# A change to a kernel

A Trainium2 kernel in raw Bass. Each change is traced through the code before it is run; then its result is given, and at the end why.

## The inputs

From the reference program:

~~~python
D_MODEL = 1024
BATCH = 1
SEQ = 512
DEPTH = 2
DEC_BATCH = 8
DEC_SEQ = 1
PAST_LEN = 4096
PAGE_SIZE = 128
N_MIXERS = 2
N_S5 = (DEPTH + 1) // 2
N_HG = DEPTH // 2
S5_GROUP = 16
S5_GROUPS = D_MODEL // S5_GROUP
S5_STATE = 64
S5_DT_MIN = 0.001
S5_DT_MAX = 0.1
HG_DK = 128
HG_HEADS = D_MODEL // HG_DK
HG_DV = D_MODEL // HG_HEADS
HG_WIDTH = HG_HEADS * HG_DK
HG_CHUNK = 64
N_MEM = 256
MEM_HEADS = 4
MEM_HD = D_MODEL // MEM_HEADS
FFN_DIM = 2816
EPS = 1e-6
kernel_name = "hybrid_s5_hgrn2_macaron_memxattn_step"
~~~

The reference program's inputs, by name, type and shape:

~~~text
x_prompt: float32 [1, 512, 1024]
x_sample: float32 [8, 1, 1024]
mem_prompt: float32 [1, 256, 1024]
state_s5_re: float32 [1, 8, 64, 64]
state_s5_im: float32 [1, 8, 64, 64]
state_hgrn: float32 [1, 8, 8, 128, 128]
cache_mem_k: float32 [2, 8, 256, 4, 256]
cache_mem_v: float32 [2, 8, 256, 4, 256]
ffn1_norm: float32 [2, 1024]
ffn1_w_in: float32 [2, 1024, 5632]
ffn1_w_out: float32 [2, 2816, 1024]
mix_norm: float32 [2, 1024]
xattn_norm: float32 [2, 1024]
mem_norm: float32 [2, 1024]
xattn_w_q: float32 [2, 1024, 1024]
xattn_w_kv: float32 [2, 1024, 2048]
xattn_w_o: float32 [2, 1024, 1024]
ffn2_norm: float32 [2, 1024]
ffn2_w_in: float32 [2, 1024, 5632]
ffn2_w_out: float32 [2, 2816, 1024]
s5_a_re: float32 [1, 64, 64]
s5_a_im: float32 [1, 64, 64]
s5_log_dt: float32 [1, 64]
s5_b_re: float32 [1, 64, 64, 16]
s5_b_im: float32 [1, 64, 64, 16]
s5_c_re: float32 [1, 64, 16, 64]
s5_c_im: float32 [1, 64, 16, 64]
s5_d: float32 [1, 64, 16]
s5_w_glu: float32 [1, 1024, 2048]
hg_w_in: float32 [1, 1024, 4096]
hg_lb_logits: float32 [2, 1024]
hg_norm: float32 [1, 128]
hg_w_out: float32 [1, 1024, 1024]
final_norm: float32 [1024]
~~~

## The kernel

This version passes the check below. Parts that the changes do not touch are left out, as marked.

~~~python
import math
import numpy as np
import concourse.bass as bass
from concourse import mybir
F32 = mybir.dt.float32
F32R = mybir.dt.float32r
I32 = mybir.dt.int32
ALU = mybir.AluOpType
ACT = mybir.ActivationFunctionType
AX = mybir.AxisListType
P = 128
D = 1024
KD = D // P
SEQ = 512
NS = 8
NT = SEQ + NS
HT = NT // 2
DEPTH = 2
FFN = 2816
FH = FFN // P // 2
NM = 256
MH = 4
EPS = 1e-6
SG, SC, SP_, CS = 64, 16, 64, 8
NJ = SG // 2
NC = SEQ // CS
CB = 8
UC = NC + 2 * NS
YC = NC + NS
# ... lines 30 to 33 left out
V_FFN1, V_MIX, V_XA, V_MEM, V_FFN2, V_FIN, V_D, V_LB, V_HG = 0, 16, 32, 48, 64, 80, 88, 96, 112
# ... lines 35 to 37 left out
        self.eng, self.sem, self.n, self.off = eng, sem, 0, 0
    def link(self, ins):
        ins.then_inc(self.sem, 1)
        self.n += 1
        self.eng.wait_ge(self.sem, self.off + self.n)
# ... lines 43 to 49 left out
BLOCKS = [("ffn1", 0), ("s5", 0), ("xattn", 0), ("ffn2", 0), ("ffn1", 1), ("hgrn", 1), ("xattn", 1), ("ffn2", 1)]
GAIN_ROW = {"ffn1": V_FFN1, "s5": V_MIX, "hgrn": V_MIX, "xattn": V_XA, "ffn2": V_FFN2}
class Groups:
    def __init__(self, groups, filled, emptied, banks=4):
        self.groups, self.filled, self.emptied, self.banks = groups, filled, emptied, banks
# ... lines 55 to 60 left out
    def all_emptied(self, eng, q):
        for owner, semaphore in self.emptied.items():
            if self.before(q, owner):
                eng.wait_ge(semaphore, self.before(q, owner))
    def emptied_of(self, eng, what, a):
        q = self.at(what, a)
        eng.wait_ge(self.emptied[self.groups[q][2]], self.before(q + 1, self.groups[q][2]))
    def first(self, what):
        return next(q for q, g in enumerate(self.groups) if g[0] == what)
    def at(self, what, a):
        return next(q for q, g in enumerate(self.groups) if g[:2] == (what, a))
# ... lines 72 to 88 left out
def trunk_kernel(nc, i_, o_):
    ST = streams()
    first_pair, at_pair = {}, 0
    for name, layer, pairs, _ in ST:
        first_pair[name, layer] = at_pair
        at_pair += pairs
    ALL_PAIRS = at_pair
    NORM_ROW = [GAIN_ROW[b] + KD * l for b, l in BLOCKS] + [V_FIN]
# ... lines 97 to 101 left out
    def at(name, shape, dtype, offset):
        return nc.alloc_sbuf_tensor_at(name, shape, dtype, offset=offset)
    base = (nc.sbuf_base + 63) // 64 * 64
    TILE = NT * 4
# ... lines 106 to 108 left out
    o_al = off; off += KD * TILE
# ... lines 110 to 113 left out
    o_hid = off; off += 2 * FH * TILE
    o_small = off; off += 16640
    o_s0 = off; off += 33536
# ... lines 117 to 119 left out
    xT = at("xT", [P, KD, NT], F32, o_x)
# ... lines 121 to 125 left out
    h_hi = at("h_hi", [P, FH, NT], F32R, o_hid)
    h_lo = at("h_lo", [P, FH, NT], F32R, o_hid + FH * TILE)
    s = o_small
# ... lines 129 to 135 stand in the diff
    t1 = at("t1", [P, NT], F32, s); s += TILE
    t2 = at("t2", [P, NT], F32, s); s += TILE
    t3 = at("t3", [P, NT], F32, s); s += TILE
    t4 = at("t4", [P, NT], F32, s); s += TILE
    sqt = at("sqt", [P, NT], F32, s); s += TILE
    acc = at("acc", [P, NT], F32, s); s += TILE
# ... lines 142 to 155 left out
    m_hi = [at(f"m_hi{l}", [P, KD, NM], F32R, (o_kv + 16384, o_s0)[l]) for l in range(DEPTH)]
    m_lo = [at(f"m_lo{l}", [P, KD, NM], F32R, (o_kv + 24576, o_s0 + 8192)[l]) for l in range(DEPTH)]
# ... lines 158 to 160 left out
    kv_raws, kv_his, kv_los = (raw, kvr1), (w_hi, kvh1), (w_lo, kvl1)
# ... lines 162 to 226 left out
    c = o_s0
    bRaw = at("bRaw", [P, 2, NJ, SC], F32, c); c += 4096
    cRaw = at("cRaw", [P, 2, 8, P], F32, c); c += 8192
# ... lines 230 to 235 stand in the diff
    ldrow = at("ldrow", [96, 2], F32, c + 512); c += 4096
    bZ = at("bZ", [P, 2, NJ, 2, SC], F32, c)
    bTmp = at("bTmp", [P, NJ * SC], F32, c); c += 8192
# ... lines 239 to 249 left out
    hfin = at("hfin", [P, 2, NJ], F32, c); c += 256
    lam1 = at("lam1", [P, 2, NJ], F32, c); c += 256
# ... lines 252 to 261 stand in the diff
    wCS = [at(f"wCS{e}", [P, NJ, NC], F32, (o_s0 + 12288, o_s0)[e]) for e in range(2)]
    wTmp = at("wTmp", [P, NJ, NC // 2], F32, o_s0 + 8192)
    rot = nc.dram_tensor("rot", (2, 2, P, NJ // 2 * NC), F32, kind="Internal").ap()
    sTF = [at(f"sTF{h}", [P, 4, 2, 4, P], F32, o_kv + (16384, 0)[h]) for h in range(2)]
# ... lines 266 to 271 stand in the diff
    s5_g = nc.dram_tensor("s5_g", (NJ, P, 256), F32, kind="Internal").ap()
    s5_t = nc.dram_tensor("s5_t", (P, SG, 256), F32, kind="Internal").ap()
# ... lines 274 to 277 left out
    mis = nc.alloc_psum_tensor("mis", [P, 4, 512], F32)
    def lslot(j, n=NT):
        return lin[:, j, :, 0:HT] if n == NT else lin[:, j, 0, 0:n]
    def two(ap):
        return ap.rearrange("p (a b) -> p a b", a=2)
# ... lines 283 to 286 left out
    def sem(name):
        return nc.alloc_semaphore(name)
# ... lines 289 to 293 left out
    chunk_done = sem("chunk_done")
    used = [sem("used0"), sem("used1")]
    a_hi_done = sem("a_hi_done")
    a_lo_done = sem("a_lo_done")
    squares_done = sem("squares_done")
    sums_done = sem("sums_done")
    root_done = sem("root_done")
# ... lines 301 to 303 left out
    dve_step, act_step, pool_step = sem("dve_step"), sem("act_step"), sem("pool_step")
    f_out = sem("f_out")
# ... lines 306 to 313 stand in the diff
    s5p_fill, s5p_void = sem("s5p_fill"), {"dve": sem("s5p_void_dve"), "act": sem("s5p_void_act")}
    s5_fill, s5_void = sem("s5_fill"), {"dve": sem("s5_void_dve"), "act": sem("s5_void_act")}
# ... lines 316 to 318 left out
    s5_z, s5_scanned, s5_fin = sem("s5_z"), sem("s5_scanned"), sem("s5_fin")
# ... lines 320 to 334 left out
    vec_tr, vec_done = sem("vec_tr"), sem("vec_done")
# ... lines 336 to 341 left out
    kv_hi, kv_lo, kv_mm, kv_ev = sem("kv_hi"), sem("kv_lo"), sem("kv_mm"), sem("kv_ev")
# ... lines 343 to 393 left out
        return sum(per.get(s_[0], 0) for s_ in ST[:n])
# ... lines 395 to 421 left out
    made = [("Q", 0, "act")]
# ... lines 423 to 435 left out
    XA_SCALE = 1.0 / math.sqrt(D // MH)
    made = []
# ... lines 438 to 458 left out
    made = [("m", q, "dve") for q in range(4)]
# ... lines 460 to 466 left out
    S5P = Groups(made, s5p_fill, s5p_void, banks=4)
    MEM_NORM = {("ffn1_in0", 0, 4 + v // 2, v % 2): v for v in range(3)}
    MEM_SPLIT = {("ffn1_in0", 0, 5 + (v + 1) // 2, (v + 1) % 2): (v // 4, KD // 4 * (v % 4)) for v in range(8)}
# ... lines 470 to 490 stand in the diff
    for q, (what, a, _) in enumerate(made):
        S5_ORDER.append(("group", q))
        if q + 1 == S5G.after("FU"):
            S5_ORDER += [("kv", c) for c in KV_AFTER[None]]
        if what == "Y" and a[1] == 1:
# ... lines 496 to 507 stand in the diff
        return dst, bank[0:YC, :].rearrange("n (j t c) -> n t j c", j=4, t=CS)
# ... lines 509 to 511 left out
    s5_norm = next((r for r, (b, l) in enumerate(BLOCKS) if b == "s5"), None)
# ... lines 513 to 535 left out
    with block:
        @block.sync
        def _(sp):
# ... lines 539 to 585 left out
            def kv_memory(l):
                if l:
                    sp.wait_ge(chunk_done, 2 * first_pair["ffn2_in0", 0])
                else:
                    sp.wait_ge(s5_fill, S5G.at("FU", 7) + 1)
# ... lines 591 to 593 left out
            def kv_load(l, c):
                e, v = c % 2, KV * l + c
                if c >= 2:
                    sp.wait_ge(kv_lo, v - 1)
                elif l == 0:
                    sp.wait_ge(lo_ready, 2 * first_pair["glu", 0] - 1 + c)
                sp.dma_start(kv_raws[l][:, e, 0:KD, :], kv_column(l, c)).then_inc(kv_raw[e], 16)
            def s5_tables_in(q):
                sp.dma_start(sTab[q % 3][:].rearrange("p v (g n) -> p (v g) n", g=2), s5_t[:, 4 * q:4 * q + 4, 0:P])\
                    .then_inc(s5_tab_in[q % 3], 16)
                sp.dma_start(sTabG[q % 3][:], s5_g[2 * q:2 * q + 2].rearrange("j p n -> p j n"))\
                    .then_inc(s5_tab_in[q % 3], 16)
            def rotation_in(half, which):
                t = {"C": rotC[half], "S": rotS[half]}[which]
                sp.dma_start(t[:].rearrange("p j n -> p (j n)"), rot[half, "CS".index(which)])\
                    .then_inc(s5_rot_in[half], 16)
            def s5_loads():
                sp.wait_ge(chunk_done, 2 * first_pair["ffn1_out1", 0])
# ... lines 612 to 617 left out
                sp.wait_ge(s5_k_out, 16 * CS * 8)
                sp.wait_ge(s5_zeros_out, 16 * (CS - 1))
                sp.wait_ge(s5_rot, 1)
                for half in range(2):
                    j_ = slice(half * NJ // 2, (half + 1) * NJ // 2)
# ... lines 623 to 630 stand in the diff
                sp.wait_ge(s5_fill, 1)
                rotation_in(1, "C")
# ... lines 633 to 647 stand in the diff
                        sp.dma_start(raw[:, q + 4 - KV, 0:KD, :], src[:, :, bass.ds(column, P)])\
                            .then_inc(raw_arrived[q + 4 - KV], 16)
                    elif kind == "group" and S5G.groups[q][0] == "Y":
                        u, g = S5G.groups[q][1]
                        if 2 * u + g + 3 < NJ // 2:
                            sp.wait_ge(s5_fill, q + 1)
# ... lines 654 to 672 left out
            def sample_states_in(h):
# ... lines 674 to 676 left out
                elif h == 0:
                    sp.wait_ge(chunk_done, 2 * first_pair["hg_in", 1])
# ... lines 679 to 765 left out
        def _(pool):
# ... lines 767 to 786 left out
            for m in range(1, KD // 2):
# ... lines 788 to 791 left out
                else:
                    ins.then_inc(squares_done, 1)
# ... lines 794 to 799 left out
            pool.wait_ge(squares_done, 1)
# ... lines 801 to 813 left out
            def kv_low(l):
                for c in range(KV):
                    e, v = c % 2, KV * l + c
                    wait(pool, kv_lo, v)
                    pool.wait_ge(kv_hi, v + 1)
                    pool.tensor_tensor(kv_los[l][:, e, 0:KD, :], kv_raws[l][:, e, 0:KD, :],
                                       kv_his[l][:, e, 0:KD, :].bitcast(F32), ALU.subtract).then_inc(kv_lo, 1)
            def squares(n, r):
                one = ST[n][0] == "glu"
                pool.wait_ge(sums_done, r)
                def body(p, i, first, last):
                    if not first and not last:
                        step.loop(i, 1, 2 if one else 4)
                    for j in range(1 if one else 2):
                        m = i if one else 2 * i + j
                        pool.wait_ge(used[1 if one else j], p + 1)
                        if first and j == 0:
                            step.link(pool.tensor_tensor(acc[:], xT[:, 0, :], xT[:, 0, :], ALU.mult))
                            continue
                        if last and j == 1 and r in (s5_norm, NORMS - 1):
# ... lines 834 to 842 stand in the diff
                            step.link(ins)
                    if not first and not last:
                        step.done(ST[n][2] - 2)
                over_pairs(pool, n, body)
            def attend(layer):
                pool.wait_ge(chunk_done, 2 * first_pair["xq", layer] + 1)
# ... lines 849 to 869 left out
            def s5_discretize():
# ... lines 871 to 880 left out
                pool.tensor_tensor(ld, ld, v[6], ALU.add).then_inc(s5_square, 1)
# ... lines 882 to 916 left out
                for g in range(2):
                    rows = slice(64 * g, 64 * g + 64)
                    for e in range(2):
# ... lines 920 to 925 stand in the diff
                    pool.nop().then_inc(s5_tables, 1)
# ... lines 927 to 931 left out
            def rotations():
# ... lines 933 to 950 left out
                pool.wait_ge(s5p_fill, len(S5P.groups))
# ... lines 952 to 958 left out
                while n < NC:
# ... lines 960 to 969 left out
                    link(pool.tensor_tensor(s1, s1, tmp, ALU.add))
                    n *= 2
                pool.wait_ge(chunk_done, 2 * first_pair["ffn1_out1", 0])
# ... lines 973 to 983 stand in the diff
                pool.wait_ge(chunk_done, 2 * first_pair["ffn1_out1", 1])
# ... lines 985 to 1040 left out
        def _(act):
# ... lines 1042 to 1048 left out
            def root(r):
                act.wait_ge(sums_done, r + 1)
                act.activation(two(t1[:]), mis[:, 0:2, 0:HT], ACT.Sqrt, bias=eps[:, 0:1],
                               scale=1.0 / D).then_inc(root_done, 1)
            def gain_hi(m, row):
                act.activation(tile(a_hi, m), tile(xT, m), ACT.Copy,
                               scale=vec[:, bass.ds(row + m, 1)]).then_inc(a_hi_done, 1)
# ... lines 1056 to 1069 left out
            def kv_split(l, c):
                e, v = c % 2, KV * l + c
                act.wait_ge(kv_raw[e], 16 * (v // 2 + 1))
                if c >= 2:
                    act.wait_ge(kv_mm, v - 1)
                else:
                    act.wait_ge(chunk_done, 2 * first_pair["ffn2_in0", 0] if l else 2 * first_pair["glu", 0] - 1 + c)
                act.activation(kv_his[l][:, e, 0:KD, :], kv_raws[l][:, e, 0:KD, :], ACT.Copy).then_inc(kv_hi, 1)
# ... lines 1078 to 1159 left out
            def attend(layer):
                G, X = XAG[layer], xa[layer]
                for q, (what, a, owner) in enumerate(G.groups):
                    bank = xa_bank(q)
                    if what == "O":
# ... lines 1165 to 1168 left out
                        act.activation(h_hi[:, 2 * h + e, 0:SEQ], bank, ACT.Copy).then_inc(X["o_hi"], 1)
                    if what == "V":
                        act.wait_ge(X["fill"], q + 1)
                        act.activation(h_hi[:, 0:KD, SEQ:NT].rearrange("p (h d) b -> p h d b", d=2), rows_of(bank),
                                       ACT.Copy).then_inc(h_hi_done, KD)
# ... lines 1174 to 1181 left out
                    elif what == "S":
# ... lines 1183 to 1186 left out
                        for t in range(2):
                            u = 2 * h + e
                            ins = act.activation(pP[:, u % 4, t, :], bank[:, t * NM:(t + 1) * NM], ACT.Exp,
                                                 bias=nmx[:, u, t:t + 1], scale=XA_SCALE, accum_out=den[:, u, t:t + 1])
                        ins.then_inc(X["void"]["act"], 1)
                    elif what == "P":
# ... lines 1193 to 1196 left out
                        act.activation(pT[:, h % 2, :, 256 * e:256 * e + 256],
                                       bank.rearrange("p (m t) -> p m t", m=2), ACT.Copy).then_inc(X["void"]["act"], 1)
# ... lines 1199 to 1202 left out
            def s5_sines():
                act.wait_ge(s5_phase, 1)
                act.activation(sm[:, 4, :], sm[:, 3, :], ACT.Sin).then_inc(s5_sin, 1)
                act.activation(sm[:, 5, :], sm[:, 3, :], ACT.Sin, scale=0.5).then_inc(s5_sin, 1)
# ... lines 1207 to 1237 stand in the diff
                        if q == KV - 1:
                            act.wait_ge(kv_mm, KV - 1)
                            split(first_pair["glu", 0], 0, KD)
# ... lines 1241 to 1261 stand in the diff
                            ins = act.activation(dst[:, u], src[:, u], ACT.Copy, scale=scale[:, u:u + 1])
                        ins.then_inc(s5_void["act"], 1)
                        continue
                    if what == "U":
                        dst, src = sU[:, 4 * a:4 * a + 4, :], bank[:, 0:4 * UC].rearrange("p (g n) -> p g n", g=4)
                    elif what == "FU":
                        dst = sFH[:, :, 2 * a:2 * a + 2, 1:]
                        src = bank[:, 0:4 * UC].rearrange("p (j e n) -> p e j n", j=2, e=2)
# ... lines 1270 to 1286 stand in the diff
                for h in range(HH + 3):
                    g, e, d, p, b = h - 1, h - 2, h - 3, p0 + 2 * h, h % 2
# ... lines 1289 to 1301 left out
                    if h < HH:
# ... lines 1303 to 1307 left out
                        act.wait_ge(used[0], p + 1)
# ... lines 1309 to 1314 left out
                        act.activation(hgK[b][:], t3[:], ACT.Sigmoid, scale=-1.0).then_inc(f_out, 1)
                    if 0 <= d < HH:
                        G.emptied_of(act, "R", (d, 1))
                        act.activation(h_hi[:, d, :], hO[:, d, :], ACT.Copy).then_inc(h_hi_done, 1)
                    if 0 <= e < HH:
# ... lines 1320 to 1323 left out
                        act.activation(hgS[:], hO[:, e, :], ACT.Square).then_inc(hg["squares"], 1)
                    if h < HH:
# ... lines 1326 to 1330 left out
                        act.activation(bC[:], hgF[:, 0:SEQ], ACT.Ln, bias=lbv[:, 4, h:h + 1],
                                       scale=lbv[:, 5, h:h + 1]).then_inc(hg["log"], 1)
# ... lines 1333 to 1441 left out
        def _(dve):
# ... lines 1443 to 1455 left out
            def reciprocal(r):
                dve.wait_ge(root_done, r + 1)
                step.link(dve.reciprocal(rstd[:], t1[:]))
# ... lines 1459 to 1553 left out
            def hook(name, layer, i):
# ... lines 1555 to 1562 left out
                if at_ == SINES:
                    dve.wait_ge(s5_square, 1)
                    dve.reciprocal(par[:, 64:96], par[:, 64:96]).then_inc(s5_inverse, 1)
            def memory(*at_):
# ... lines 1567 to 1574 left out
                if at_ in MEM_SPLIT:
                    l, m0 = MEM_SPLIT[at_]
                    dve.wait_ge(mem_normed, 2)
                    for m in range(m0, m0 + KD // 4):
                        g = V_MEM + KD * l + m
                        dve.wait_ge(mem_hi, KD * l + m + 1)
                        dve.scalar_tensor_tensor(out=mg_lo[l][:, m, :], in0=mT[:, m, :], scalar=vec[:, g:g + 1],
                                                 in1=mg_hi[l][:, m, :].bitcast(F32), op0=ALU.mult,
                                                 op1=ALU.subtract).then_inc(mem_lo, 1)
# ... lines 1584 to 1598 stand in the diff
                for q, (what, a, owner) in enumerate(G.groups):
                    if (what, a) == ("U", 8):
                        scan(0)
                    if owner != "dve":
# ... lines 1603 to 1615 stand in the diff
                        split(first_pair["glu", 0], 0, KD)
# ... lines 1617 to 1639 stand in the diff
                    elif what == "U":
                        dst, src = sU[:, 4 * a:4 * a + 4, :], bank[:, 0:4 * UC].rearrange("p (g n) -> p g n", g=4)
                    elif what == "FU":
                        dst = sFH[:, :, 2 * a:2 * a + 2, 1:]
                        src = bank[:, 0:4 * UC].rearrange("p (j e n) -> p e j n", j=2, e=2)
                    elif what == "hfin":
                        dst, src = frow[:], bank[0:64, 0:P]
# ... lines 1647 to 1654 stand in the diff
                        dve.wait_ge(s5_void["dve"], G.before(q + 1, "dve"))
                        dve.nop().then_inc(s5_fin, 1)
                h0 = hidden_before(number("glu"))
# ... lines 1658 to 1661 left out
            def scan(half):
# ... lines 1663 to 1679 left out
                for f in range(2):
# ... lines 1681 to 1691 left out
                    dve.nop().then_inc(s5_scanned, 1)
# ... lines 1693 to 1716 left out
            def hg_in():
# ... lines 1718 to 1741 left out
                for h in range(HH + 3):
# ... lines 1743 to 1818 left out
                    if 0 <= g < HH:
                        dve.wait_ge(hg["fill"], G.at("D", (g, 1)) + 1)
                        for n in range(NHC):
                            add = hg_bank(G.at("D", (g, n % 2)))[:, (n // 2) * P:(n // 2 + 1) * P]
# ... lines 1823 to 1854 left out
            def stream(n):
# ... lines 1856 to 1862 left out
                def body(p, i, first, last):
# ... lines 1864 to 1866 left out
                    for j in range(2):
# ... lines 1868 to 1897 left out
                        else:
                            scale = 0.5 if name[:3] == "ffn" else 1.0
# ... lines 1900 to 1921 left out
            dve.wait_ge(root_done, NORMS)
# ... lines 1923 to 1932 left out
        def _(pe):
            pe.wait_ge(consts_done, 4)
            pe.wait_ge(vrows_loaded, 16 * 9)
            pe.transpose(lin[:, 0, 0, 0:P], vrows[:], ident[:]).then_inc(vec_tr, 1)
# ... lines 1937 to 1949 left out
            pe.wait_ge(vec_done, 1)
            def first_sums():
                for owner, semaphore in in_evac.items():
                    pe.wait_ge(semaphore, 4)
                for u, t in enumerate((t1, t2, t3, t4, acc)):
                    if t is acc:
                        pe.wait_ge(squares_done, 1)
# ... lines 1957 to 1961 left out
                ins.then_inc(sums_done, 1)
            def kv_multiply(l, c):
# ... lines 1964 to 1974 stand in the diff
            def kv_turn(l, c):
# ... lines 1976 to 1988 left out
            def prepare(first, end):
                G = S5P
                if first == 0:
                    pe.wait_ge(root_done, 1)
                for q, (what, a, owner) in list(enumerate(G.groups))[first:end]:
# ... lines 1994 to 2012 left out
                    elif what == "F":
                        pe.wait_ge(s5_tables, 2 * (a // 2) + 1)
                        for u in range(4):
                            ins = pe.transpose(bank[:, u * P:(u + 1) * P],
                                               sTF[a // 8][:, a // 2 % 4, u % 2, 2 * (a % 2) + u // 2, :], ident[:])
                    else:
# ... lines 2019 to 2027 stand in the diff
                if at_ in PREP:
# ... lines 2029 to 2033 left out
            def sums(r):
                pe.wait_ge(squares_done, r + 1)
# ... lines 2036 to 2038 left out
                ins.then_inc(sums_done, 1)
            def attend(layer):
                G, X = XAG[layer], xa[layer]
                for j in range(2):
                    pe.wait_ge(used[j], first_pair["xo", layer])
                pe.wait_ge(kv_ev, KV * (layer + 1))
                pe.wait_ge(kv_ev2, KV * (layer + 1))
                for q, (what, a, owner) in enumerate(G.groups):
                    bank = xa_bank(q)
                    if q == 0:
                        pe.wait_ge(root_done, norm_of["xq", layer] + 1)
# ... lines 2050 to 2109 left out
            def s5():
                G, last = S5G, None
# ... lines 2112 to 2134 stand in the diff
                            pe.wait_ge(root_done, s5_norm + 1)
                        kv_step(0, q)
                        continue
                    if kind == "kv end":
                        kv_turn(0, KV - 1)
                        continue
# ... lines 2141 to 2150 stand in the diff
                        pe.wait_ge(s5_state_in, 64)
                        for e in range(2):
                            for f in range(2):
                                ins = pe.transpose(bank[:, (2 * e + f) * P:(2 * e + f + 1) * P], hrow[:, e, f, :],
# ... lines 2155 to 2170 stand in the diff
                                               sX[:, g, :, :].rearrange("n s c -> n (s c)"),
                                               ident[0:UC, 0:UC])
# ... lines 2173 to 2181 left out
                    elif what == "hfin":
                        pe.wait_ge(s5_scanned, 4)
# ... lines 2184 to 2190 left out
                    elif what == "Y":
# ... lines 2192 to 2194 left out
                        else:
                            pe.wait_ge(s5_scanned, 1 + u // 2)
                            G.reuse(pe, q + 1)
                            for t in (2 * u, 2 * u + 1):
                                pe.wait_ge(s5_tab_in[t % 3], 16 * 2 * (t // 3 + 1))
                                for v in range(2):
# ... lines 2201 to 2206 left out
                                    for e in range(2):
                                        for g in range(2):
                                            rows = slice(64 * g, 64 * g + 64)
                                            ins, last = last, pe.matmul(dst[g], sFH[rows, e, j, 0:YC],
# ... lines 2211 to 2464 left out
    arrays, ins, outs = {}, {}, {}
# ... lines 2466 to 2468 left out
        ins[name] = nc.dram_tensor(f"in_{name}_dram", a.shape, _mybir.dt.from_np(a.dtype), kind="ExternalInput").ap()
# ... lines 2470 to 2474 left out
~~~

## The check

Each version is built for the chip and then run in the instruction-level simulator with its race detector on. The run must end, and the outputs must be finite and agree with the reference within bounds. A version can fail by a data race, a semaphore race, a deadlock, NaN or inf, wrong values, a read of memory that it has not written, or a refusal by the build. The simulator fills memory that was never written with NaN and refuses most reads of bytes that still belong to an earlier tile. The race detector takes semaphore waits and drains, with what follows from them, as order. Queue order serves between TensorE's matmuls and transposes, except in the row-tile case below; on another engine it does not order a compute instruction's write after an earlier compute instruction's read, whatever the distance. It also counts as data races, when nothing orders them, two engines on one PSUM bank and 32-partition quadrant, reads included; two matmuls from different row tiles of one tiling mode into one bank and quadrant; and two Pool instructions in which different Q7 cores both read or both write the same 16 partitions, the cores being counted from each operand's start partition. A wait on an engine's compute instruction covers its earlier compute instructions. Most reads of SBUF or PSUM bytes last written under another tensor's name are refused, padding included.

## Change 1, to the kernel above

~~~diff
--- before.py
+++ after.py
@@ -129,7 +129,8 @@
     ident = at("ident", [P, P], F32, s); s += 512
     ones = at("ones", [P, P], F32, s); s += 512
     zeros = at("zeros", [P, P], F32, s); s += 512
-    eps = at("eps", [P, 1], F32, s); s += 32
+    eps = at("eps", [P, 1], F32, s)
+    spare = at("spare", [P, 1], F32, s + 16); s += 32
     vec = at("vec", [P, NVEC], F32, s); s += 480
     assert s == o_small + 2048
     rstd = at("rstd", [P, NT], F32, s); s += TILE
@@ -230,6 +231,7 @@
     sTmp = at("sTmp", [P, 576], F32, o_s0 + 9216)
     sGe = [at(f"sGe{e}", [P, 2, 4, CS + 1, SC], F32, o_s0 + 4608 * e) for e in range(2)]
     sKst = at("sKst", [2 * SC, 4, P], F32, o_s0 + 31360)
+    dD = at("dD", [P, KD, SC], F32, o_s0 + 11520)
     bBar = at("bBar", [P, 2, NJ, SC], F32, c); c += 4096
     cT = at("cT", [P, 2, NJ, SC], F32, c)
     prow = at("prow", [96, P], F32, c)
@@ -252,10 +254,10 @@
     decay = at("decay", [P, NJ], F32, c); c += 128
     rN = at("rN", [UC, CS], F32, c); c += 32
     rowN = at("rowN", [UC, CS], F32, c); c += 32
-    accS = at("accS", [P, 2, 2, NS], F32, c); c += 128
+    accS = at("accS", [P, 2, NS], F32, c); c += 64
     assert c <= o_al
     rotR = at("rotR", [P, NJ // 2, 1 + UC], F32, o_ah)
-    rotC = [at(f"rotC{h}", [P, NJ // 2, NC], F32, (o_s0 + 28672, o_hid + 37120)[h]) for h in range(2)]
+    rotC = [at(f"rotC{h}", [P, NJ // 2, NC], F32, (o_al + 12288, o_hid + 37120)[h]) for h in range(2)]
     rotS = [at(f"rotS{h}", [P, NJ // 2, NC], F32, (o_small + 2048 + 5 * TILE, o_hid + 41216)[h]) for h in range(2)]
     rot_tmp = [at(f"rot_tmp{e}", [P, 2, NJ // 4, NC], F32, o_small + 2048 + TILE + 4096 * e) for e in range(2)]
     wave = at("wave", [P, 3, NJ], F32, o_s0 + 28672)
@@ -266,6 +268,7 @@
     sFe = [at(f"sFe{a}", [P, 2, 4, CS, SC], F32, o_kv + (16384, 0)[a // 4] + 4096 * (a % 4)) for a in range(8)]
     u32 = at("u32", [P, KD, NT], F32, o_al)
     sZ = at("sZ", [P, 6, CS, UC], F32, o_al)
+    sZ6 = at("sZ6", [P, CS, UC], F32, o_small + 2048 + 3 * TILE)
     sU = at("sU", [P, SG, UC], F32, o_s0)
     sTab = [at(f"sTab{e}", [P, 2, 256], F32, o_s0 + 20480 + 4096 * e) for e in range(3)]
     sTabG = [at(f"sTabG{e}", [P, 2, 256], F32, o_s0 + 22528 + 4096 * e) for e in range(3)]
@@ -306,8 +309,7 @@
     gated = sem("gated")
     s5_rows, s5_bc, s5_small = sem("s5_rows"), sem("s5_bc"), sem("s5_small")
     s5_sin, s5_phase, s5_square, s5_inverse = sem("s5_sin"), sem("s5_phase"), sem("s5_square"), sem("s5_inverse")
-    s5_packed, s5_turned = sem("s5_packed"), sem("s5_turned")
-    row_sums, row_roots, row_scale = sem("row_sums"), sem("row_roots"), sem("row_scale")
+    s5_packed, row_scale = sem("s5_packed"), sem("row_scale")
     s5_rot, s5_rot_out = sem("s5_rot"), sem("s5_rot_out")
     s5_rot_in = [sem("s5_rot_in0"), sem("s5_rot_in1")]
     s5_tables = sem("s5_tables")
@@ -470,21 +472,24 @@
     MEM_PARK = {("ffn1_in0", 0, 8): 0, ("ffn1_in0", 0, 10): 1}
     SINES = ("ffn1_in0", 0, 5)
     made = []
+    X_OWNER = ("dve", "act", "dve", "dve", "act", "dve", "dve", "dve")
     for hf in range(2):
-        made += [("X", (4 * hf + f, e), "act" if e else "dve") for f in range(4) for e in range(2)]
+        made += [("X", (4 * hf + f, e), X_OWNER[2 * f + e]) for f in range(4) for e in range(2)]
         if hf == 0:
             made += [("U", q, "dve" if q % 2 else "act") for q in range(8)]
     made += [("FU", q, "dve" if q % 2 else "act") for q in range(8)] + [("h0", 0, "dve")]
     made += [("U", 8 + q, "act") for q in range(8)] + [("FU", 8 + q, "act") for q in range(8)]
-    made += [("Y", (u, g), "act") for u in range(4) for g in range(2)] + [("hfin", 0, "dve")]
-    made += [("y", (f, e), "dve") for f in range(4) for e in range(2)]
+    made += [("Y", (u, g), "act") for u in range(4) for g in range(2)]
+    made += [("y", (f, e), "act") for f in range(4) for e in range(2)]
     for u in range(4, 8):
-        made += [("Y", (u, 0), "act"), ("Y", (u, 1), "dve")]
-        if u > 4:
-            made += [("y", (u - 1, e), "dve") for e in range(2)]
+        made += [("Y", (u, 0), "act"), ("Y", (u, 1), "dve" if u > 4 else "act")]
+        if u == 4:
+            made += [("hfin", 0, "dve")]
+        else:
+            made += [("y", (u - 1, e), "act") for e in range(2)]
         if u == 6:
             made += [("hs1", 0, "dve")]
-    made += [("y", (7, e), "dve") for e in range(2)]
+    made += [("y", (7, e), "act") for e in range(2)]
     S5G = Groups(made, s5_fill, s5_void, banks=6)
     KV_AFTER = {None: [0, 1, 2], 0: [3, 4], 1: [5, 6], 2: [7, 8], 3: [9, 10], 4: [11, 12], 5: [13, 14], 6: [15], 7: []}
     S5_ORDER = []
@@ -496,12 +501,13 @@
             S5_ORDER += [("kv", c) for c in KV_AFTER[a[0]]]
             if KV_AFTER[a[0]][-1:] == [KV - 1]:
                 S5_ORDER.append(("kv end", 0))
-    GELU_AFTER = {4: (0, 1), 5: (2, 3), 6: (4,), 7: (6, 7)}
     def x_rows(a, bank):
         f, e = a
         steps = slice(4 * (1 - e), 4 * (1 - e) + 4)
         dst = sX[:, 8 * (f % 4):8 * (f % 4) + 8, steps, :].rearrange("n g s c -> n s g c")
         return dst, bank[0:UC, :].rearrange("n (s g c) -> n s g c", s=4, g=8), rN[:, steps]
+    def z_of(f):
+        return sZ6 if f == 6 else sZ[:, f % 7]
     def y_out_of(a, bank):
         u, g = a
         dst = sY[:, u % 4].rearrange("n t (j g c) -> n t j g c", j=4, g=2)[:, :, :, g, :]
@@ -623,8 +629,7 @@
                     for u, t in enumerate(wCS):
                         sp.dma_start(rot[half, u], t[:, j_, :].rearrange("p j n -> p (j n)")).then_inc(s5_rot_out, 16)
                 sp.wait_ge(s5_rot_out, 16 * 4)
-                rotation_in(0, "C")
-                for q in range(2):
+                for q in range(3):
                     s5_tables_in(q)
                 kv_load(0, 0)
                 kv_load(0, 1)
@@ -633,15 +638,14 @@
                 rotation_in(1, "S")
                 sp.wait_ge(sums_done, s5_norm + 1)
                 rotation_in(0, "S")
-                for c in (2, 3):
-                    kv_load(0, c)
+                kv_load(0, 2)
+                sp.wait_ge(s5_fill, S5G.at("X", (5, 1)) + 1)
+                rotation_in(0, "C")
+                kv_load(0, 3)
                 kv_memory(0)
                 for kind, q in S5_ORDER:
                     if kind == "kv" and q + 4 < KV:
                         kv_load(0, q + 4)
-                        if q == 1:
-                            sp.wait_ge(s5_scanned, 2)
-                            s5_tables_in(2)
                     elif kind == "kv" and q + 2 < KV:
                         sp.wait_ge(kv_lo, q + 3)
                         column, src = weights(number("glu"), 0, q + 4 - KV)
@@ -834,9 +838,6 @@
                             continue
                         step.link(pool.tensor_tensor(sqt[:], tile(xT, m), tile(xT, m), ALU.mult))
                         ins = pool.tensor_tensor(acc[:], acc[:], sqt[:], ALU.add)
-                        if last and r == s5_norm:
-                            step.link(ins)
-                            ins = pool.tensor_copy(accS[:, 0], acc[:, SEQ:NT].unsqueeze(1).to_broadcast([P, 2, NS]))
                         if last and j == (0 if one or r in (s5_norm, NORMS - 1) else 1):
                             ins.then_inc(squares_done, 1)
                         else:
@@ -920,6 +921,13 @@
                         link(pool.tensor_copy(bZ[rows, e, :, g, :], bBar[rows, e]))
                 S5P.emptied_of(pool, "c", (1, 1))
                 pool.wait_ge(s5p_fill, S5P.at("c", (1, 1)) + 1)
+                pool.wait_ge(vec_done, 1)
+                fold = sTmp[:, 0:112]
+                link(pool.tensor_tensor(fold[:, 0:64], ident[:, 0:64], ident[:, 64:128], ALU.add))
+                link(pool.tensor_tensor(fold[:, 64:96], fold[:, 0:32], fold[:, 32:64], ALU.add))
+                link(pool.tensor_tensor(fold[:, 96:112], fold[:, 64:80], fold[:, 80:96], ALU.add))
+                link(pool.tensor_tensor(dD[:], fold[:, 96:112].unsqueeze(1).to_broadcast([P, KD, SC]),
+                                        vec[:, V_D:V_D + KD].unsqueeze(2).to_broadcast([P, KD, SC]), ALU.mult))
                 pool.wait_ge(mem_out, 16 * 2 * DEPTH)
                 for a in range(8):
                     table_part(pool, link, sFe[a], CS, bBar, (ALU.subtract, ALU.add), 4 * a, 4 * a + 4, sTmp)
@@ -973,11 +981,13 @@
                 link(pool.tensor_copy(lam1[:], pw[:, :, 1, :]))
                 link(pool.tensor_copy(decay[:], wave[:, 2]))
                 link(pool.memset(sZ[:, :, :, NC:], 0.0))
+                link(pool.memset(sZ6[:, :, NC:], 0.0))
                 link(pool.memset(rotR[:], 0.0))
                 link(pool.tensor_copy(rotR[:, :, 2:NC + 1], decay[:, 0:NJ // 2].unsqueeze(2)
                                       .to_broadcast([P, NJ // 2, NC - 1])))
                 pool.nop().then_inc(s5_rot, 1)
             def s5():
+                pool.wait_ge(row_scale, 1)
                 kv_low(0)
                 pool.wait_ge(s5_scanned, 4)
             def hgrn_constants():
@@ -1207,31 +1217,28 @@
             def s5():
                 G, p0 = S5G, first_pair["ffn1_out1", 0]
                 act.wait_ge(s5_rot, 1)
-                for f in range(6):
+                for f in range(7):
                     act.wait_ge(used[f % 2], p0 + f // 2 + 1)
                     gain = vec[:, NORM_ROW[s5_norm] + f:NORM_ROW[s5_norm] + f + 1]
-                    act.activation(sZ[:, f, :, 0:NC], xT[:, f, 0:SEQ].rearrange("p (n s) -> p s n", s=CS), ACT.Copy,
-                                   scale=gain)
-                    act.activation(sZ[:, f, 0, NC:YC], xT[:, f, SEQ:NT], ACT.Copy, scale=gain)
-                    act.activation(sZ[:, f, CS - 1, YC:UC], xT[:, f, SEQ:NT], ACT.Copy, scale=gain).then_inc(s5_packed, 1)
-                kv_split(0, 0)
-                act.activation(t1[:, 0:1], eps[:, 0:1], ACT.Sqrt)
+                    z = z_of(f)
+                    act.activation(z[:, :, 0:NC], xT[:, f, 0:SEQ].rearrange("p (n s) -> p s n", s=CS), ACT.Copy, scale=gain)
+                    act.activation(z[:, 0, NC:YC], xT[:, f, SEQ:NT], ACT.Copy, scale=gain)
+                    act.activation(z[:, CS - 1, YC:UC], xT[:, f, SEQ:NT], ACT.Copy, scale=gain).then_inc(s5_packed, 1)
+                    if f == 5:
+                        kv_split(0, 0)
+                        act.activation(spare[:], eps[:, 0:1], ACT.Sqrt)
                 act.wait_ge(used[1], first_pair["glu", 0])
-                act.activation(t2[:], xT[:, KD - 1, :], ACT.Square)
-                act.activation(accS[:, 1], xT[:, KD - 1, SEQ:NT].unsqueeze(1).to_broadcast([P, 2, NS]), ACT.Square)\
-                    .then_inc(s5_packed, 1)
-                act.wait_ge(row_sums, 1)
+                act.activation(t2[:], xT[:, KD - 1, :], ACT.Square).then_inc(s5_packed, 1)
+                kv_split(0, 1)
+                act.wait_ge(sums_done, s5_norm + 1)
                 act.activation(rowN[:], mis[0:UC, 2, 0:CS], ACT.Sqrt, bias=eps[0:UC, 0:1], scale=1.0 / D)\
-                    .then_inc(row_roots, 1)
+                    .then_inc(root_done, 1)
                 act.wait_ge(s5_rot_out, 16 * 4)
                 act.wait_ge(row_scale, 1)
                 def hidden(tiles):
-                    act.wait_ge(s5_turned, tiles[-1] + 1)
                     for k in tiles:
+                        G.emptied_of(act, "y", (k, 1))
                         act.activation(h_hi[:, k, :], u32[:, k, :], ACT.Copy).then_inc(h_hi_done, 1)
-                def gelu(k):
-                    G.emptied_of(act, "y", (k, 1))
-                    act.activation(u32[:, k, :], u32[:, k, :], ACT.Gelu_apprx_tanh).then_inc(s5_turned, 1)
                 for kind, q in S5_ORDER:
                     if kind == "kv":
                         kv_step(0, q)
@@ -1241,21 +1248,14 @@
                         continue
                     if kind == "kv end":
                         kv_tokens(0, KV - 1)
-                        gelu(5)
-                        hidden(range(3))
                         continue
                     what, a, owner = G.groups[q]
-                    if (what, a) == ("U", 0):
-                        act.wait_ge(sums_done, s5_norm + 1)
-                        act.activation(two(rstd[:]), mis[:, 2:4, 0:HT], ACT.Sqrt, bias=eps[:, 0:1],
-                                       scale=1.0 / D).then_inc(root_done, 1)
-                        kv_split(0, 1)
                     if owner != "act":
                         continue
                     act.wait_ge(s5_fill, q + 1)
                     bank = s5_bank(q)
                     if what == "X":
-                        if a == (4, 1):
+                        if a[0] >= 4:
                             act.wait_ge(s5_fill, G.first("U") + 8)
                         dst, src, scale = x_rows(a, bank)
                         for u in range(4):
@@ -1270,17 +1270,20 @@
                     elif what == "Y":
                         if a == (0, 0):
                             act.wait_ge(s5_fill, G.after("X"))
-                        if a == (4, 0):
-                            act.wait_ge(s5_fill, G.at("y", (3, 1)) + 1)
                         dst, src = y_out_of(a, bank)
+                    elif what == "y":
+                        f, e = a
+                        if e == 0:
+                            act.activation(u32[:, f, SEQ:NT], bank[:, NC:YC], ACT.Gelu_apprx_tanh)
+                        act.activation(u32[:, f, 0:SEQ].rearrange("p (n s) -> p n s", s=CS)[:, :, 4 * e:4 * e + 4],
+                                       bank[:, 0:4 * YC].rearrange("p (t n) -> p n t", t=4)[:, 0:NC, :],
+                                       ACT.Gelu_apprx_tanh).then_inc(s5_void["act"], 1)
+                        if e:
+                            hidden({5: range(3), 6: range(3, 5), 7: range(5, KD)}.get(f, ()))
+                        continue
                     act.activation(dst, src, ACT.Copy).then_inc(s5_void["act"], 1)
-                    if what == "Y":
-                        for k in GELU_AFTER.get(a[0], ()):
-                            gelu(k)
-                            if k == 6:
-                                hidden(range(3, 5))
-                act.wait_ge(s5_fill, len(G.groups))
-                hidden(range(5, KD))
+                    if (what, a) == ("FU", 15):
+                        act.activation(spare[:], eps[:, 0:1], ACT.Gelu_apprx_tanh)
             def hg_in():
                 G, x, p0 = HG, hidden_before(number("hg_out", 1)), first_pair["hg_in", 1]
                 POOLS = 2 + len(LEVELS)
@@ -1584,15 +1587,19 @@
             def s5():
                 G, link = S5G, step.link
                 dve.wait_ge(s5_rot, 1)
-                for f in range(6, KD):
-                    dve.wait_ge(used[f % 2], first_pair["glu", 0])
-                    dve.wait_ge(s5_fill, G.at("X", (f - 6, 1)) + 1)
-                    gain = vec[:, NORM_ROW[s5_norm] + f:NORM_ROW[s5_norm] + f + 1]
-                    dve.tensor_scalar(sZ[:, f - 6, :, 0:NC], xT[:, f, 0:SEQ].rearrange("p (n s) -> p s n", s=CS), gain, None,
-                                      ALU.mult)
-                    dve.tensor_scalar(sZ[:, f - 6, 0, NC:YC], xT[:, f, SEQ:NT], gain, None, ALU.mult)
-                    dve.tensor_scalar(sZ[:, f - 6, CS - 1, YC:UC], xT[:, f, SEQ:NT], gain, None, ALU.mult).then_inc(s5_z, 1)
-                dve.wait_ge(row_roots, 1)
+                f = KD - 1
+                dve.wait_ge(used[1], first_pair["glu", 0])
+                dve.wait_ge(s5_fill, G.at("X", (0, 1)) + 1)
+                gain = vec[:, NORM_ROW[s5_norm] + f:NORM_ROW[s5_norm] + f + 1]
+                z = z_of(f)
+                dve.tensor_scalar(z[:, :, 0:NC], xT[:, f, 0:SEQ].rearrange("p (n s) -> p s n", s=CS), gain, None, ALU.mult)
+                dve.tensor_scalar(z[:, 0, NC:YC], xT[:, f, SEQ:NT], gain, None, ALU.mult)
+                dve.tensor_scalar(z[:, CS - 1, YC:UC], xT[:, f, SEQ:NT], gain, None, ALU.mult).then_inc(s5_z, 1)
+                dve.wait_ge(squares_done, s5_norm + 1)
+                dve.wait_ge(s5_packed, KD)
+                link(dve.tensor_tensor(acc[:], acc[:], t2[:], ALU.add))
+                dve.tensor_copy(accS[:], acc[:, SEQ:NT].unsqueeze(1).to_broadcast([P, 2, NS])).then_inc(s5_z, 1)
+                dve.wait_ge(root_done, s5_norm + 1)
                 dve.reciprocal(rN[:], rowN[:]).then_inc(row_scale, 1)
                 dve.wait_ge(row_scale, 1)
                 dve.wait_ge(s5_rot_out, 16 * 4)
@@ -1603,13 +1610,6 @@
                         continue
                     if what == "hfin":
                         scan(1)
-                        dve.wait_ge(root_done, s5_norm + 1)
-                        link(dve.reciprocal(rstd[:], rstd[:]))
-                        for f in range(KD):
-                            ins = dve.scalar_tensor_tensor(
-                                out=u32[:, f, :], in0=xT[:, f, :], in1=rstd[:], op0=ALU.mult, op1=ALU.mult,
-                                scalar=vec[:, NORM_ROW[s5_norm] + f:NORM_ROW[s5_norm] + f + 1])
-                        link(ins)
                     if (what, a) == ("Y", (5, 1)):
                         sample_states()
                     if (what, a) == ("Y", (7, 1)):
@@ -1617,23 +1617,11 @@
                     dve.wait_ge(s5_fill, q + 1)
                     bank = s5_bank(q)
                     if what == "X":
-                        if a == (4, 0):
+                        if a[0] >= 4:
                             dve.wait_ge(s5_fill, G.first("U") + 8)
                         dst, src, scale = x_rows(a, bank)
                         dve.tensor_tensor(dst, src, scale.unsqueeze(2).unsqueeze(3).to_broadcast([UC, 4, 8, SC]), ALU.mult)\
                             .then_inc(s5_void["dve"], 1)
-                        continue
-                    if what == "y":
-                        f, e = a
-                        d = vec[:, V_D + f:V_D + f + 1]
-                        if e == 0:
-                            dve.scalar_tensor_tensor(out=u32[:, f, SEQ:NT], in0=u32[:, f, SEQ:NT], scalar=d,
-                                                     in1=bank[:, NC:YC], op0=ALU.mult, op1=ALU.add)
-                        seg = u32[:, f, 0:SEQ].rearrange("p (n s) -> p n s", s=CS)[:, :, 4 * e:4 * e + 4]
-                        dve.scalar_tensor_tensor(
-                            out=seg, in0=seg, scalar=d,
-                            in1=bank[:, 0:4 * YC].rearrange("p (t n) -> p n t", t=4)[:, 0:NC, :],
-                            op0=ALU.mult, op1=ALU.add).then_inc(s5_void["dve"], 1)
                         continue
                     if what == "h0":
                         dst, src = hs0[:], bank.rearrange("p (e b j) -> p e b j", e=2, b=NS)
@@ -1647,8 +1635,6 @@
                     elif what == "hs1":
                         dst, src = hrow[:].rearrange("p e f n -> p (e f n)"), bank
                     elif what == "Y":
-                        if a == (4, 1):
-                            dve.wait_ge(s5_fill, G.at("y", (3, 1)) + 1)
                         dst, src = y_out_of(a, bank)
                     dve.tensor_copy(dst, src).then_inc(s5_void["dve"], 1)
                     if what == "hfin" or what == "hs1":
@@ -1964,11 +1950,13 @@
                 e, v = c % 2, KV * l + c
                 if c == 0:
                     pe.wait_ge(mem_in[l], 32)
-                pe.wait_ge(kv_lo, v + 1)
+                pe.wait_ge(kv_hi, v + 1)
                 wait(pe, kv_ev, v - 1)
                 wait(pe, kv_ev2, v - 1)
-                for k in range(KD):
-                    for u, (w, x) in enumerate(((kv_his[l], m_hi[l]), (kv_his[l], m_lo[l]), (kv_los[l], m_hi[l]))):
+                for u, (w, x) in enumerate(((kv_his[l], m_hi[l]), (kv_his[l], m_lo[l]), (kv_los[l], m_hi[l]))):
+                    if u == 2:
+                        pe.wait_ge(kv_lo, v + 1)
+                    for k in range(KD):
                         ins = pe.matmul(kv_bank(c)[:, 0:NM], w[:, e, k, :], x[:, k, :],
                                         start=k == 0 and u == 0, stop=k == KD - 1 and u == 2)
                 ins.then_inc(kv_mm, 1)
@@ -2019,9 +2007,11 @@
                         pe.wait_ge(s5_tables, 2 * a + 2)
                         for u in range(4):
                             for e in range(2):
-                                ins = pe.matmul(bank[0:2 * SC, u * P:(u + 1) * P],
-                                                bZ[:, e, 4 * a + u, :, :].rearrange("p g c -> p (g c)"),
-                                                sGe[a % 2][:, e, u, 0:CS, :], start=e == 0, stop=e == 1)
+                                pe.matmul(bank[0:2 * SC, u * P:(u + 1) * P],
+                                          bZ[:, e, 4 * a + u, :, :].rearrange("p g c -> p (g c)"),
+                                          sGe[a % 2][:, e, u, 0:CS, :], start=e == 0, stop=False)
+                            ins = pe.matmul(bank[0:2 * SC, u * P:u * P + SC], ident[:, 2 * SC * u:2 * SC * (u + 1)],
+                                            dD[:, a, :], start=False, stop=True)
                     ins.then_inc(s5p_fill, 1)
             def hook(name, layer, i):
                 at_ = (name, layer, i)
@@ -2112,23 +2102,12 @@
                 S5P.all_emptied(pe, len(S5P.groups))
                 pe.wait_ge(root_done, s5_norm)
                 def token_sums():
-                    pe.wait_ge(squares_done, s5_norm + 1)
-                    pe.wait_ge(s5_packed, 7)
+                    pe.wait_ge(s5_z, 2)
                     for k in range(CS):
-                        for u, t in enumerate((acc, t2)):
-                            pe.matmul(mis[0:NC, 2, k:k + 1], t[:, 0:SEQ].rearrange("p (n s) -> p s n", s=CS)[:, CS - 1 - k],
-                                      ones[:, 0:1], start=u == 0, stop=u == 1)
-                    for u in range(2):
-                        ins = pe.matmul(mis[NC:UC, 2, 0:CS], accS[:, u].rearrange("p a b -> p (a b)"), ones[:, 0:CS],
-                                        start=u == 0, stop=u == 1)
-                    ins.then_inc(row_sums, 1)
-                def wide_sums():
-                    pe.wait_ge(row_roots, 1)
-                    for u, t in enumerate((acc, t2)):
-                        for half in range(2):
-                            ins = pe.matmul(mis[:, 2 + half, 0:HT], ones[:], t[:, half * HT:(half + 1) * HT],
-                                            start=u == 0, stop=u == 1)
-                    ins.then_inc(sums_done, 1)
+                        pe.matmul(mis[0:NC, 2, k:k + 1], acc[:, 0:SEQ].rearrange("p (n s) -> p s n", s=CS)[:, CS - 1 - k],
+                                  ones[:, 0:1], start=True, stop=True)
+                    pe.matmul(mis[NC:UC, 2, 0:CS], accS[:].rearrange("p a b -> p (a b)"), ones[:, 0:CS],
+                              start=True, stop=True).then_inc(sums_done, 1)
                 for kind, q in S5_ORDER:
                     if kind == "kv":
                         if q == 0:
@@ -2141,10 +2120,8 @@
                     what, a, owner = G.groups[q]
                     if q in (2, 4):
                         pe.wait_ge(used[q // 2 - 1], first_pair["glu", 0])
-                    if q == 4:
+                    if q == 6:
                         token_sums()
-                    if (what, a) == ("U", 0):
-                        wide_sums()
                     G.reuse(pe, q)
                     bank = s5_bank(q)
                     if what == "h0":
@@ -2155,16 +2132,17 @@
                                                    ident[:])
                     elif what == "X":
                         f, e = a
-                        if f < 6:
+                        if f < KD - 1:
                             pe.wait_ge(s5_packed, f + 1)
                         else:
-                            pe.wait_ge(s5_z, f - 5)
+                            pe.wait_ge(s5_z, 1)
                         for u in range(4):
                             step_ = 4 * e + 3 - u
-                            ins = pe.transpose(bank[0:UC, u * P:(u + 1) * P], sZ[:, f % 6, step_, :], ident[:])
+                            ins = pe.transpose(bank[0:UC, u * P:(u + 1) * P], z_of(f)[:, step_, :], ident[:])
                     elif what == "U":
-                        if a % 8 == 0:
-                            G.all_emptied(pe, q)
+                        if a % 2 == 0:
+                            for e in range(2):
+                                G.emptied_of(pe, "X", (a // 2, e))
                         for u in range(4):
                             g = (4 * a + u) % 32
                             ins = pe.transpose(bank[:, u * UC:(u + 1) * UC],
~~~

### Trace

1. The hunks, in order.
 - `spare` sits 16 bytes after `eps`.
 - `dD` is at o_s0+11520.
 - `accS` shrinks, and `rotC[0]` moves to o_al+12288.
 - `sZ6` is at o_small+2048+3*TILE.
 - Semaphores `s5_turned`, `row_sums` and `row_roots` go.
 - `X_OWNER` is new. All y groups go to ACT, `hfin` moves behind Y(4,1), and Y(4,1) goes to ACT.
 - `z_of` picks the Z buffer.
 - Sync: three tables load early, and rotation C of half 0 loads after X(5,1).
 - Pool: `accS` copy gone, `dD` built, `sZ6` memset, a `row_scale` wait.
 - ACT: seven Z tiles, Gelu straight from the bank, `hidden` inside the loop.
 - DVE: Z tile 7, acc+t2, no wide rstd, no D term.
 - PE: kv matmul order, D matmul in K, `token_sums` at q=6, finer waits for U.

2. `spare` and `accS`. `eps` takes bytes 0..3 and `spare` 16..19 of a 32-byte field. Only ACT writes `spare` and nothing reads it. `accS` is 2*8*4 = 64 bytes, matching `c += 64`. Both fit.

3. `dD` bytes. `sTmp` ends at 9216+2304 = 11520, `dD` ends at 12032, and `bBar` starts at 12288. `cRaw` spans 4096..12288, so is it still being read? Pool first waits `s5p_fill` for c(1,1), the same wait that frees `sTmp`. `wTmp` (8192..12288) is used in `rotations` after `s5p_fill >= len(S5P.groups)`. Closed on both sides.

4. `dD` values. The three adds fold 128 columns of `ident` to 64, 32, 16, giving [p%16 == c]. The product gives D[128k+p] on that diagonal. `ident` and `vec` are covered by `vec_done`, which follows PE's `consts_done` and `vec_tr`. For u, `ident[:, 32u:32u+32]` selects rows 32u..32u+31, so the output is D of channel 128a+32u+m, at m%16 == c, in columns of step 0. That is lag 0 of group pair 4a+u. Operands are F32 and the output starts at partition 0.

5. Does a later start lose the D addition? Per u: e=0 start clears the bank's bits in the quadrant and writes 128 columns, e=1 adds, and the D matmul adds on 16 columns whose bits are set. Only then does the next u start. The Trainium skill (PSUM) says cleared bits leave data alone and that last_mm has no effect, so on a chip the unstopped 112 columns are sound. PE waits `s5_tables`, raised after `dD`.

6. `sZ6` is 8*80*4 = 2560 bytes: all of t3 and 480 bytes of t4. It misses t2 (2T..3T) and `rotS[0]` (5T on). Columns 0:64 of every step come from ACT, and 64:80 from the memset, save the sample columns that ACT then writes in steps 0 and CS - 1. Later, `rot_tmp` overlaps it. Its printed shape suits scan temporaries, and DVE reaches scan(0) after its own X(7,1), whose `s5_fill` wait follows PE's reads for X(6,*). The new Pool memset follows `chunk_done` of ffn1_in1. Whether a gate evacuation still uses t3 or t4 there stands in lines left out; nothing printed shows one.

7. Z slots. `z_of(7)` = sZ[0]; DVE waits fill of X(0,1). X(0..6) wait `s5_packed` 1..7, and X(7) waits `s5_z` 1. ACT's Square makes `s5_packed` 8 = KD, which DVE awaits. Pool's `acc` holds tiles 0..6 with `squares_done`; DVE adds t2 with a link, copies `accS`, and raises `s5_z` to 2. PE's `token_sums` waits 2. Both increments are DVE's, in order.

8. Does `token_sums` at q=6 deadlock? DVE needs X(0,1) filled (q=1), `used`, and ACT's eighth pack. ACT's `kv_split(0,1)` wants `chunk_done`, from work before s5, and `kv_raw`, from a load that Sync issues before its first `s5_fill` wait. Then sums_done, root_done, row_scale, and the X evacuations release bank q=6-6. Pool's `row_scale` wait follows the same chain. No cycle.

9. `rotC[0]` takes o_al 12288..16384, over sZ[4] and sZ[5] (10240..15360). Sync waits fill of X(5,1), index +1, hence all reads of slots 4 and 5. X(6) and X(7) use `sZ6` and slot 0. u32 tile 5 starts at 10400 and is first written at y(5,0), after Y(4,*) waited `s5_scanned` 3, past scan(0). `s5_rot_in[0]` still totals 32, though S now precedes C; the wait in scan is left out.

10. The third table pair at o_s0+28672..32768 overlaps `wave` and `sKst`. Sync has waited `s5_rot` (after `decay` copied from `wave`) and all of `s5_k_out`. The removed `s5_scanned` wait only protected the old `rotC[0]`.

11. Sync cycle? Before X(5,1) PE has no kv step, since KV_AFTER[None] comes after the last FU. `kv_load(0,2)` needs `kv_lo` 1, and `kv_load(0,3)` needs 2: Pool after kv_hi 1 and 2. Both are supplied.

12. kv multiply: PE waits `kv_hi` for the first sixteen matmuls and `kv_lo` before u==2. The only start is k=0,u=0, the only stop k=7,u=2, and `ins` is the last. `kv_los` reuse is held because `kv_hi` v+1 follows `kv_mm` v-1.

13. U waits: a=0 X(0,*), a=2 X(1,*), a=8 X(4,*), a=14 X(7,*). Each X fills eight groups, two U groups read them, and banks are held by `G.reuse`. X writes of the second half wait `G.first("U")+8` on both owners.

14. hfin: DVE owns no Y or y before it, so it reaches `scan(1)` without needing Y(4,*). PE at Y(4,0) awaits `s5_scanned` 3, which scan(1) raises. With Y(4,1) on DVE that would have locked; the split `u > 4` avoids it.

15. sY slot reuse: Y(4,0) writes slot 0 after ACT has itself waited fills of y(0..3,*). DVE's Y(5,1) waits a fill count beyond y(3,1). The removed waits are subsumed. PE's waits before y are left out.

16. Gelu and hidden: y writes 0:SEQ in two halves and SEQ:NT at e=0. `hidden` then waits `s5_void["act"]` through y(k,1), already issued even for k=7. The bank now holds y + D*u, so the old term is not lost, and sample columns NC:YC enter at step 0, lag 0. u32 no longer needs rstd. `root_done` and `sums_done` each still rise once.

17. Weighing: every new overlap and count closes on printed lines. The riskiest new access is the Pool memset of `sZ6` over t3/t4, held by the `chunk_done` wait and then by `s5_rot` for ACT. Next is `rotC[0]` over sZ, closed by the X(5,1) wait. The forecast is a pass, with residual doubt over the unseen gate temporaries.

Verdict before the run: it passes the check (chance of passing: 76 in 100).

### Result

The version was refused by the build.

~~~text
AssertionError: SBUF tensor spare_61 offset=147536 not aligned to 32
  line 2450, in kernel: trunk_kernel(nc, ins, outs)
  line 133, in trunk_kernel: spare = at("spare", [P, 1], F32, s + 16); s += 32
  line 103, in at: return nc.alloc_sbuf_tensor_at(name, shape, dtype, offset=offset)
~~~

## Trying a fix

The build refuses `spare` at offset 147536, which is 16 past a multiple of 32. Line 133 of the message is the new `spare = at("spare", [P, 1], F32, s + 16)`: `s` is 147520, where `eps` begins and a multiple of 32, so the added 16 breaks the rule inside `at`. Step 2 checked only that the bytes fit. The field has no second aligned start, since `vec` follows after 32 bytes and the assert fixes the total at 2048. The repair can give ACT a write-only word that lives as long as `eps`. Widening `eps` to two columns takes 8 of its 32 bytes; every printed bias is column 0, so column 1 can receive both dummy activations. Room freed by `accS` would be aligned, but its later users are not all printed. The other new offsets, among them 11520, 12288 and 3 * 2080, are multiples of 32.

~~~diff
--- before.py
+++ after.py
@@ -130,6 +130,5 @@
     ones = at("ones", [P, P], F32, s); s += 512
     zeros = at("zeros", [P, P], F32, s); s += 512
-    eps = at("eps", [P, 1], F32, s)
-    spare = at("spare", [P, 1], F32, s + 16); s += 32
+    eps = at("eps", [P, 2], F32, s); s += 32
     vec = at("vec", [P, NVEC], F32, s); s += 480
     assert s == o_small + 2048
@@ -1227,5 +1226,5 @@
                     if f == 5:
                         kv_split(0, 0)
-                        act.activation(spare[:], eps[:, 0:1], ACT.Sqrt)
+                        act.activation(eps[:, 1:2], eps[:, 0:1], ACT.Sqrt)
                 act.wait_ge(used[1], first_pair["glu", 0])
                 act.activation(t2[:], xT[:, KD - 1, :], ACT.Square).then_inc(s5_packed, 1)
@@ -1284,5 +1283,5 @@
                     act.activation(dst, src, ACT.Copy).then_inc(s5_void["act"], 1)
                     if (what, a) == ("FU", 15):
-                        act.activation(spare[:], eps[:, 0:1], ACT.Gelu_apprx_tanh)
+                        act.activation(eps[:, 1:2], eps[:, 0:1], ACT.Gelu_apprx_tanh)
             def hg_in():
                 G, x, p0 = HG, hidden_before(number("hg_out", 1)), first_pair["hg_in", 1]
~~~

The misaligned allocation is gone and the 2048-byte total is unchanged. ACT writes bytes 4 to 7 of `eps`, apart from the bias in bytes 0 to 3, and no printed line reads them. A left-out use of the whole of `eps` as a bias would now have two columns, which is unlikely. The larger doubt is a second fault, since the build stopped before any instruction: `sZ6` over t3 and t4, the left-out waits before y, and the rotation loads are all untested. Chance of passing: 66 in 100.

The patched version failed with a data race.

~~~text
RaceCondition: Single-core race (core 0)
WRITE(sZ6_229) without proper synchronization with prior op READ(t3_65) which is DVE instruction #197, but this WRITE is only synchronized with DVE instructions through #191.
Prior Instruction I-6332 : DVE TensorTensor wait:S[h_hi_done]>=22 out=[dt.float32r@h_lo_56_set+5200:[[5720, 128], [1, 520]]] in=[dt.float32@t3_65_set:[[520, 128], [1, 520]], dt.float32@h_hi_55_set+5200:[[5720, 128], [1, 520]]] op=AluOpType.subtract  update:S[h_lo_done]++1
Current Instruction I-2298 :  PL Memset wait:S[pool_step]>=343 out=[dt.float32@sZ6_229_set+64:[[640, 128], [80, 8], [1, 16]]] mode=Const constant=0  update:S[pool_step]++1
~~~

### A second try, on top of the first

The run shows that the first fault is gone: the kernel builds, and a race that the refusal hid now shows. The write is Pool's `pool.memset(sZ6[:, :, NC:], 0.0)`, I-2298. The prior read is DVE's instruction 197, I-6332: it takes `t3` into `h_lo` tile 10 (5200 / 520), after `h_hi_done` 22, so it is the last hidden tile before `ffn1_out1`. `sZ6` begins on `t3`. The printed wait for `chunk_done` 2 * first_pair["ffn1_out1", 0] proves only that PE finished the input chunks; DVE still splits their result, and is covered only through 191. Step 6 left this open. The memset needs an order after that split. The first pair of `ffn1_out1` contracts every hidden tile, likely behind `h_lo_done`, so its two chunks supply it. ACT's packing already follows `used`.

~~~diff
--- before.py
+++ after.py
@@ -981,4 +981,5 @@
                 link(pool.tensor_copy(decay[:], wave[:, 2]))
                 link(pool.memset(sZ[:, :, :, NC:], 0.0))
+                pool.wait_ge(chunk_done, 2 * first_pair["ffn1_out1", 0] + 2)
                 link(pool.memset(sZ6[:, :, NC:], 0.0))
                 link(pool.memset(rotR[:], 0.0))
~~~

Two more chunks of PE follow the last `h_lo` tile, so DVE's read of `t3`, and the gate work on `t4` behind the same tile, come before the memset. Pool owes that pair nothing in printed lines: its squares come after it and `s5_rot` serves only the later S5 work, so no cycle is seen. The doubts are a left-out use of t3 or t4 in the output pairs, and later faults in the long change. Chance of passing: 68 in 100.

The patched version passed the check.

The run confirms both repairs under the check; the patched version was not run on a chip. The new wait orders the memset after the read of `t3`, so it cures the race. That PE's first output pair supplies the order was a guess at left-out lines, borne out by the pass. It also holds back the `rotR` work behind it, which does not touch `t3`; the wait and the memset could stand together just before `pool.nop()`.

## Why change 1 failed

Two rules decide. By the build's message, a tensor that `at` places in SBUF must start at a multiple of 32 bytes; before the change `eps` alone held that field, at its aligned start. The Trainium skill's SBUF page asks only that an operand start at a multiple of its element size, so column 1 of `eps`, 4 bytes in, is legal.

By the check's race rule, a write on one engine must be ordered, by waits or drains and what follows from them, after the other engine's earlier read. Before the change, Pool cleared `sZ` at `o_al` and `rotR` at `o_ah` at this point, and nothing in the `o_small` area where `t3` lies.

On a chip. The build refuses this version, so no program exists and nothing reaches a chip.

The trace in hindsight. Step 2 went wrong: it closed with "Both fit" after checking bytes and users, and assumed that a tensor may start at any free byte. The printed code hints otherwise: `eps` holds 4 bytes per partition, yet its line advances `s` by 32, and `base` is rounded up to 64. One remainder, 16, would have raised the question.

Step 6 rightly asked whether work in left-out lines still uses t3 or t4 when `sZ6` is cleared, but went on because nothing printed showed one. Step 17 then turned that open point into "every new overlap and count closes on printed lines" and called the memset held by the `chunk_done` wait. That wait counts what PE has finished, not what DVE has still to split from it. The first try's run showed the open point to be a real race.

To carry over. When a change places a new tensor at a hand-computed SBUF offset, take the offset modulo the builder's 32-byte tensor alignment as well as checking for overlap. When it lies over old temporaries, ask for an order after their last reads and writes: a count of the matmuls that feed such a reader does not give it.
